# The wait for the last slot's final store moves from inside the critical section to just after it

A Trainium2 kernel in Tile, reviewed for correctness before it was run.

## The reference

~~~python
import numpy as np
def setup_inputs():
    batch, seq_len, vocab = 8, 1024, 8192
    logits = np.random.randn(batch, seq_len, vocab).astype(np.float32)
    labels = np.random.randint(0, vocab, (batch, seq_len)).astype(np.int32)
    return {
        "logits": logits,
        "labels": labels,
    }
def reference(logits: np.ndarray, labels: np.ndarray) -> np.ndarray:
    logits_max = np.max(logits, axis=-1, keepdims=True)
    exp_logits = np.exp(logits - logits_max)
    softmax = exp_logits / np.sum(exp_logits, axis=-1, keepdims=True)
    batch, seq_len, vocab = logits.shape
    one_hot = np.zeros_like(logits)
    batch_idx = np.arange(batch)[:, None]
    seq_idx = np.arange(seq_len)[None, :]
    one_hot[batch_idx, seq_idx, labels] = 1.0
    return (softmax - one_hot).astype(np.float32)
import numpy as _np_drawn
_drawn = setup_inputs
def setup_inputs():
    _np_drawn.random.seed(115843249)
    return _drawn()
~~~

## The kernel before

This version passed the check below.

~~~python
from contextlib import ExitStack
import concourse.bass as bass
import concourse.tile as tile
from concourse import mybir
from concourse._compat import with_exitstack
P = 128
G = 2
SLOTS = 3
R = SLOTS * G
@with_exitstack
def tile_cross_entropy_backward_kernel(
    ctx: ExitStack,
    tc: tile.TileContext,
    logits: bass.AP,
    labels: bass.AP,
    out: bass.AP,
):
    nc = tc.nc
    fp32 = mybir.dt.float32
    i32 = mybir.dt.int32
    i16 = mybir.dt.int16
    Act = mybir.ActivationFunctionType
    Alu = mybir.AluOpType
    x_nv = logits.flatten_outer_dims()
    o_nv = out.flatten_outer_dims()
    N, V = x_nv.shape
    T = N // P
    B = T // G
    lab_bp = labels.rearrange("a b -> (a b)").rearrange("(b q) -> b q", q=G * P)
    x_b = x_nv.rearrange("(b p j) v -> b p j v", p=P, j=G)
    o_b = o_nv.rearrange("(b p j) v -> b p j v", p=P, j=G)
    const = ctx.enter_context(tc.tile_pool(name="const", bufs=1))
    psum = ctx.enter_context(tc.tile_pool(name="psum", bufs=1, space=bass.MemoryType.PSUM))
    X = const.tile([P, SLOTS, G, V], fp32)
    lab_raw = const.tile([B, G * P], labels.dtype)
    lab_f = const.tile([B, G, P], fp32)
    ident = const.tile([B, B], fp32)
    lab = const.tile([P, G, B], fp32)
    m, s, r = (const.tile([P, T], fp32, name=n) for n in ("m", "s", "r"))
    iota = psum.tile([P, V], i16)
    lab_ps = iota[:].bitcast(fp32)[:, :T].rearrange("p (j b) -> p j b", j=G)
    with tc.tile_critical():
        sem = tc.alloc_semaphore
        got = [[sem(f"got{i}{q}") for q in range(2)] for i in range(SLOTS)]
        put = [[sem(f"put{i}{q}") for q in range(2)] for i in range(SLOTS)]
        lab_got, dve, pe, pool = (sem(n) for n in ("lab_got", "dve", "pe", "pool"))
        count = {}
        def run(engine, waits, counter, method, **operands):
            for w in waits[:-1]:
                engine.wait_ge(*w)
            instruction = getattr(engine, method)(**operands)
            for w in waits[-1:]:
                instruction._wait_ge(*w)
            step = 16 if method == "dma_start" else 1
            instruction.then_inc(counter, step)
            count[counter.name] = count.get(counter.name, 0) + step
            return counter, count[counter.name]
        w_raw = run(nc.scalar, [], lab_got, "dma_start", out=lab_raw[:], in_=lab_bp)
        w = run(nc.gpsimd, [], pool, "memset", ap=ident[:], constant=0.0)
        w_ident = run(
            nc.gpsimd, [w], pool, "affine_select",
            out=ident[:], in_=ident[:], compare_op=Alu.not_equal, fill=1.0,
            base=0, pattern=[[-1, B]], channel_multiplier=1,
        )
        made = X[:, SLOTS - 1, G - 1, :].bitcast(i16)[:, :V]
        w_made = run(
            nc.gpsimd, [], pool, "iota", out=made, pattern=[[1, V]], base=0, channel_multiplier=0
        )
        step = mybir.dt.size(labels.dtype) // 4
        lab32 = lab_raw[:].bitcast(i32).rearrange("b (p j s) -> b j p s", j=G, s=step)
        w_lab = run(nc.vector, [w_raw], dve, "tensor_copy", out=lab_f[:], in_=lab32[:, :, :, 0])
        for j in range(G):
            w = run(
                nc.tensor, [w_ident, w_lab], pe, "transpose",
                out=lab_ps[:, j, :], in_=lab_f[:, j, :], identity=ident[:],
            )
        w_turned = run(nc.vector, [w], dve, "tensor_copy", out=lab[:], in_=lab_ps)
        w_iota = run(
            nc.vector, [w_turned, w_made], dve, "tensor_scalar",
            out=iota[:].bitcast(i32), in0=made.bitcast(i32), scalar1=0, scalar2=None, op0=Alu.bitwise_or,
        )
        def per_parity(name):
            return [sem(f"{name}{j}") for j in range(G)]
        max_of, exp_of, inv_of, scl_of, sub_of = map(per_parity, ("max", "exp", "inv", "scl", "sub"))
        def slot(k):
            return X[:, k // G, k % G, :]
        def column(a, k):
            return a[:, k : k + 1]
        def load(t):
            b, j = divmod(t, G)
            k = t % R
            after = [(put[k // G][q], t // R * 16) for q in range(G)] if t >= R else []
            after = after[j : j + 1] or [w_iota] * (t == R - 1)
            run(nc.sync, after, got[k // G][j], "dma_start", out=slot(k), in_=x_b[b, :, j, :])
        def row_max(k, n):
            run(
                nc.vector, [(got[k // G][k % G], n)], max_of[k % G], "tensor_reduce",
                out=column(m, k), in_=slot(k), axis=mybir.AxisListType.X, op=Alu.max, negate=True,
            )
        def row_exp(k, n):
            run(
                nc.scalar, [(max_of[k % G], n)], exp_of[k % G], "activation", out=slot(k),
                in_=slot(k), func=Act.Exp, bias=column(m, k), scale=1.0, accum_out=column(s, k),
            )
        def invert(k, n):
            run(
                nc.vector, [(exp_of[k % G], n)], inv_of[k % G], "reciprocal",
                out=column(r, k), in_=column(s, k),
            )
        def row_scale(k, n, c=slice(0, V)):
            run(
                nc.scalar, [(inv_of[k % G], n)], scl_of[k % G], "activation", out=slot(k)[:, c],
                in_=slot(k)[:, c], func=Act.Copy, bias=0.0, scale=column(r, k),
            )
        def subtract(k, n, label, c=slice(0, V)):
            run(
                nc.vector, [(scl_of[k % G], n)], sub_of[k % G], "scalar_tensor_tensor",
                out=slot(k)[:, c], in0=iota[:, c], scalar=label, in1=slot(k)[:, c],
                op0=Alu.is_equal, op1=Alu.subtract, reverse1=True,
            )
        def store(k, n, target, c=slice(0, V)):
            run(
                nc.scalar, [(sub_of[k % G], n)], put[k // G][k % G], "dma_start",
                out=target[:, c], in_=slot(k)[:, c],
            )
        def counter(engine, first):
            reg = engine.alloc_register(f"from{first}")
            engine.reg_mov(reg, first)
            return reg
        ROUNDS = T // R
        for t in range(T):
            load(t)
        row_max(0, 16)
        row_exp(0, 1)
        done = [counter(nc.vector, q + 1) for q in range(SLOTS)]
        landed = counter(nc.vector, 16)
        with nc.vector.Fori(0, ROUNDS * SLOTS, SLOTS) as b:
            for k in range(R):
                invert(k, done[k // G])
                if k == R - 1:
                    nc.vector.reg_add(landed, landed, 16)
                row_max((k + 1) % R, landed)
                subtract(k, done[k // G], lab[:, k % G, bass.ds(b + k // G, 1)])
            for reg in done:
                nc.vector.reg_add(reg, reg, SLOTS)
        done = [counter(nc.scalar, q + 1) for q in range(SLOTS)]
        with nc.scalar.Fori(0, ROUNDS * SLOTS, SLOTS) as b:
            for k in range(R):
                row_scale(k, done[k // G])
                if k == R - 1:
                    for reg in done[: SLOTS - 1]:
                        nc.scalar.reg_add(reg, reg, SLOTS)
                row_exp((k + 1) % R, done[(k + 1) % R // G])
                target = o_b[bass.ds(b + k // G, 1), :, k % G, :]
                store(k, done[k // G], target.rearrange("o p v -> (o p) v"))
            nc.scalar.reg_add(done[-1], done[-1], SLOTS)
        for t in range(ROUNDS * R, T - 1):
            k, n = t % R, t // G + 1
            invert(k, n)
            row_max(k + 1, 16 * (ROUNDS + 1))
            row_scale(k, n)
            row_exp(k + 1, n + k % G)
            subtract(k, n, lab[:, t % G, t // G : t // G + 1])
            store(k, n, o_b[t // G, :, t % G, :])
        k, n = (T - 1) % R, B
        invert(k, n)
        for q in range(4):
            c = slice(q * V // 4, (q + 1) * V // 4)
            row_scale(k, n, c)
            subtract(k, n + q, lab[:, G - 1, B - 1 : B], c)
        half = V // 2
        store(k, n + 1, o_b[B - 1, :, G - 1, :], slice(0, half))
        store(k, n + 3, o_b[B - 1, :, G - 1, :], slice(half, V))
        stored = {}
        for t in range(T):
            stored[t % R] = stored.get(t % R, 0) + 16
        stored[k] += 16
        for q in sorted(range(R), key=lambda q: (k - q) % R):
            nc.scalar.wait_ge(put[q // G][q % G], stored[q])
_INS = ['logits', 'labels']
_OUTS = [((8, 1024, 8192), 'float32')]
def kernel(**inputs):
    import numpy as _np
    import concourse.bacc as _bacc
    import concourse.tile as _tile
    from concourse import mybir as _mybir
    from concourse.bass_utils import run_bass_kernel_spmd as _run
    nc = _bacc.Bacc("TRN2", target_bir_lowering=False, num_devices=1)
    arrays, args = {}, []
    for name in _INS:
        a = _np.ascontiguousarray(inputs[name])
        if a.dtype.kind in "iu":
            a = a.astype(_np.int64)
        arrays[f"in_{name}_dram"] = a
        args.append(nc.dram_tensor(f"in_{name}_dram", a.shape, _mybir.dt.from_np(a.dtype), kind="ExternalInput").ap())
    for i, (shape, dtype) in enumerate(_OUTS):
        dt = _mybir.dt.from_np(_np.dtype(dtype))
        args.append(nc.dram_tensor(f"out_{i}_dram", shape, dt, kind="ExternalOutput").ap())
    with _tile.TileContext(nc) as tc:
        tile_cross_entropy_backward_kernel(tc, *args)
    r = _run(nc, [arrays], core_ids=[0])
    got = tuple(r.results[0][f"out_{i}_dram"] for i in range(len(_OUTS)))
    return got[0]
~~~

## The change

The kernel streams 64 row tiles through six SBUF slots under hand-written semaphores and ends by waiting for every store. This version keeps the waits for the five older slots inside the critical section. It issues the wait for the newest store after the section closes, so that leaving the section can overlap the last transfer. The kernel still cannot end before that store has landed.

~~~diff
--- before.py
+++ after.py
@@ -174,10 +174,11 @@
         stored = {}
         for t in range(T):
             stored[t % R] = stored.get(t % R, 0) + 16
         stored[k] += 16
-        for q in sorted(range(R), key=lambda q: (k - q) % R):
+        for q in sorted(set(range(R)) - {k}, key=lambda q: (k - q) % R):
             nc.scalar.wait_ge(put[q // G][q % G], stored[q])
+    nc.scalar.wait_ge(put[k // G][k % G], stored[k])
 _INS = ['logits', 'labels']
 _OUTS = [((8, 1024, 8192), 'float32')]
 def kernel(**inputs):
     import numpy as _np
~~~

## The check

The check is the build for the chip, then a run in the instruction-level simulator with its race detector on. The run must end, and the outputs must be finite and agree with the reference within bounds. The ways it can end:

A. it passes
B. a data race: two accesses to the same memory (SBUF, PSUM or DRAM) that nothing orders
C. a semaphore race: a wait that different increments can meet, or an increment or clear that is not ordered with a wait and can change what the wait sees
D. deadlock or hang: instructions wait on each other for ever, whether the build finds the cycle, the simulator stops, or the run times out
E. NaN or inf turns up in an output or on the way
F. wrong values: finite, but they differ from the reference by more than the check allows
G. a read of memory that was never written or still holds another tile's data, or an access out of bounds
H. the build refuses the kernel: no space, an operand or instruction that the hardware rules do not allow, or a check of the builder such as low-precision accumulation
I. the chip stops the program with an error

## The review, before the run

**What changed.** With N = 8192 and V = 8192, T = 64, B = 32, R = 6 and ROUNDS = 10. The last tile uses `k = 63 % 6 = 3`, so its semaphore is `put[1][1]`. Only the place of one wait differs; no DMA, compute instruction or increment changed.

**Final counts.** Slots 0 to 3 receive 11 tiles and slots 4 and 5 receive 10. `stored` is therefore 176, 176, 176, 176, 160, 160, and `stored[k] += 16` makes slot 3 equal 192 because its last tile goes out as two half stores. The inner loop now waits on slots 2, 1, 0, 5, 4 for 176, 176, 176, 160, 160. The outer wait asks for 192, which is the full total of `put[1][1]`. It cannot pass with either half missing, and no later increment exists to overshoot it. The Trainium skill's "DMA: Bandwidth & Descriptors" says that only the full 16 per transfer proves the data landed; waiting for the total satisfies that.

**Can the count be reached?** Both half stores are issued on `nc.scalar` ahead of every final wait. They wait for `sub_of[1]` at `n + 1 = 33` and `n + 3 = 35`. The four quarter subtractions raise it from 31 through 32, 33, 34, 35. VectorE needs nothing from the final waits, so there is no cycle in source order.

**Slot reuse.** The last reuse of slot 3 is `load(63)`, which waits for `put[1][1] >= 160`, ten earlier stores. The final halves can be issued only after that load has fed the chain, so they cannot satisfy its wait early. Unchanged.

**Memory still in flight at section exit.** The last half stores may still be reading `X[:, 1, 1, :]` when the section closes. Nothing allocates or writes SBUF afterwards; the pools simply close. DRAM `out` is written once per row and half, and nothing reads it on chip.

**Python scope.** `put`, `k` and `stored` are function locals and survive the `with`. `k` is still 3, because the comprehension and lambda use `q`.

**Doubtful place: `nc.scalar.wait_ge(put[k // G][k % G], stored[k])` outside the section.** It is now an ordinary instruction under Tile's scheduler, with no tile operand and no recorded dependency. Three things could go wrong.

- Hoisting: if it were placed before the section, ScalarE would wait for 192 from stores it has not issued, and hang. The section comes earlier in program order, nothing precedes it, its tiles all have free single-buffer slots, and the ready heap goes by priority. It should be placed first, and ScalarE's queue then keeps the wait behind the stores.
- Semaphore lifetime: the semaphores come from `tc.alloc_semaphore`, called on the context. If they were cleared or released at section exit, the pending increments would race the clear, or 192 would never be seen. If they live until the context ends, the wait precedes the tail drain and barrier on ScalarE, so any later clear is ordered.
- Handling of a manual wait: the builder might refuse it outside a critical section, or drop its condition when it assigns its own waits. No shown line says it does either.

**Other areas.** The label transpose, the iota in PSUM, the exp, the scaling and the one-hot subtraction are byte-for-byte the passing version. Shapes, bounds, space and numerics are unchanged.

The least trust belongs to that one outer wait. Source order, counts and the tail barrier all support it; the remaining risk is how Tile treats it.

A 0.52, B 0.05, C 0.13, D 0.14, E 0.01, F 0.02, G 0.01, H 0.11, I 0.01

Forecast: A

## The result

The version deadlocked.

~~~text
DeadlockException: Deadlock detected!
  line 200, in kernel: with _tile.TileContext(nc) as tc:
~~~

## The repair

A later version passed the same check. Against the failing version:

~~~diff
--- before.py
+++ after.py
@@ -39,7 +39,7 @@
     m, s, r = (const.tile([P, T], fp32, name=n) for n in ("m", "s", "r"))
     iota = psum.tile([P, V], i16)
     lab_ps = iota[:].bitcast(fp32)[:, :T].rearrange("p (j b) -> p j b", j=G)
-    with tc.tile_critical():
+    with tc.tile_critical(sync_engine=mybir.EngineType.DVE):
         sem = tc.alloc_semaphore
         got = [[sem(f"got{i}{q}") for q in range(2)] for i in range(SLOTS)]
         put = [[sem(f"put{i}{q}") for q in range(2)] for i in range(SLOTS)]
@@ -132,9 +132,14 @@
             load(t)
         row_max(0, 16)
         row_exp(0, 1)
-        done = [counter(nc.vector, q + 1) for q in range(SLOTS)]
-        landed = counter(nc.vector, 16)
-        with nc.vector.Fori(0, ROUNDS * SLOTS, SLOTS) as b:
+        for t in range(R):
+            k, n = t % R, t // G + 1
+            invert(k, n)
+            row_max((k + 1) % R, 16 * ((t + 1) // R + 1))
+            subtract(k, n, lab[:, t % G, t // G : t // G + 1])
+        done = [counter(nc.vector, SLOTS + q + 1) for q in range(SLOTS)]
+        landed = counter(nc.vector, 32)
+        with nc.vector.Fori(SLOTS, ROUNDS * SLOTS, SLOTS) as b:
             for k in range(R):
                 invert(k, done[k // G])
                 if k == R - 1:
@@ -170,14 +175,14 @@
             subtract(k, n + q, lab[:, G - 1, B - 1 : B], c)
         half = V // 2
         store(k, n + 1, o_b[B - 1, :, G - 1, :], slice(0, half))
-        store(k, n + 3, o_b[B - 1, :, G - 1, :], slice(half, V))
         stored = {}
         for t in range(T):
             stored[t % R] = stored.get(t % R, 0) + 16
-        stored[k] += 16
-        for q in sorted(set(range(R)) - {k}, key=lambda q: (k - q) % R):
-            nc.scalar.wait_ge(put[q // G][q % G], stored[q])
-    nc.scalar.wait_ge(put[k // G][k % G], stored[k])
+        for q in sorted(range(R), key=lambda q: (k - q) % R):
+            nc.tensor.wait_ge(put[q // G][q % G], stored[q])
+        nc.scalar.wait_ge(sub_of[k % G], n + 3)
+    last = nc.scalar.dma_start(out=o_b[B - 1, :, G - 1, half:], in_=slot(k)[:, half:])
+    tc.declare_no_dep(last.ins, f"I-{int(last.ins.name[2:]) + 9}", reason="ordered by the section's own semaphores")
 _INS = ['logits', 'labels']
 _OUTS = [((8, 1024, 8192), 'float32')]
 def kernel(**inputs):
~~~

## Which parts matter

Each of these was run through the same check:

- the repair without its part at lines 42 to 42 (from `with tc.tile_critical():`) of the failing version: passed the check
- the repair without its part at lines 135 to 137 (from `done = [counter(nc.vector, q + 1) for q in range(SLOTS)]`) of the failing version: passed the check
- only the part of the repair at lines 177 to 180 (from `stored[k] += 16`) of the failing version: failed with a data race ("RaceCondition: Single-core race (core 0) / WRITE(out_0_dram) without proper synchronization with prior op WRITE(out_0_dram) that updates put11 to 192, but this WRITE only waited on put11 >= 160. Both are SDMA packets (numbered per (queue, engine) ring, over the whole run, in the order their producers registered them): prior is packets on HWDGE queue of Activation (qActDynamicHW) engines 0,1,2,3,4,5,6,7,8,9,10,11,12,13,14,15 (#65 on engine 0); current is packets on HWDGE queue of Activation (qActDynamicHW) engines 0,1,2,3,4,5,6,7,8,9,10,11,12,13,14,15 (#6")
- the repair without its part at lines 173 to 173 (from `store(k, n + 3, o_b[B - 1, :, G - 1, :], slice(half, V))`) of the failing version: failed with a data race ("RaceCondition: Single-core race (core 0) / WRITE(out_0_dram) without proper synchronization with prior op WRITE(out_0_dram) that updates put11 to 192, but this WRITE only waited on put11 >= 160. Both are SDMA packets (numbered per (queue, engine) ring, over the whole run, in the order their producers registered them): prior is packets on HWDGE queue of Activation (qActDynamicHW) engines 0,1,2,3,4,5,6,7,8,9,10,11,12,13,14,15 (#65 on engine 0); current is packets on HWDGE queue of Activation (qActDynamicHW) engines 0,1,2,3,4,5,6,7,8,9,10,11,12,13,14,15 (#6")
- only the part of the repair at lines 42 to 42 (from `with tc.tile_critical():`) of the failing version: deadlocked, as before
- only the part of the repair at lines 135 to 137 (from `done = [counter(nc.vector, q + 1) for q in range(SLOTS)]`) of the failing version: deadlocked, as before

## Why

**The fault.** The cause is `nc.scalar.wait_ge(put[k // G][k % G], stored[k])` written after the `with tc.tile_critical():` block. The failing version differs from the passing one only in this: the wait on `put[1][1]` left the section. The other five waits stayed inside on ScalarE, as before. No store, count or compute instruction changed.

**The arithmetic is not at fault.** Slot 3 carries tiles 3, 9, ..., 63, which is eleven tiles. Ten of them are full stores and the last is two halves, so `put[1][1]` ends at 12 × 16 = 192, and `stored[k]` is 192. If ScalarE runs the wait after its stores, the wait can be met.

**Where the tool stopped.** The message points at `with _tile.TileContext(nc) as tc:`. It does not point at the later line `r = _run(nc, [arrays], core_ids=[0])`. Scheduling happens on leaving that context, so the deadlock was found while the kernel was being built, before the call that runs it.

**How it most likely comes about.** Inside the section the written order is kept as one unit. Outside it, an instruction's place depends on priority and recorded dependencies among other things, and such dependencies come from accesses to tiles and DRAM tensors, for example. The wait names a semaphore and a number and touches no tile. No tile access ties it to the section whose stores raise `put[1][1]`.

One reading fits. The build cannot see the section's increments as able to meet an outside wait. No output shown confirms it.

**What removes it.** The hunk at lines 177 to 180 deletes the outer wait. It waits for all six `put` semaphores inside the section on `nc.tensor`. It also issues the last half store after the section with `last = nc.scalar.dma_start(...)`. That store names `slot(k)[:, half:]` and `out`, so it is not a bare hand-written wait, and its completion no longer needs one.

Taken alone, this hunk got past the deadlock and failed with a data race. `store(k, n + 3, ...)` was still in the section, so the second half of the last rows was written twice. The inner store takes `put11` to 192. The outer one is ordered only behind 160, the ten stores that `load(63)` waits for.

Deleting the inner store at line 173 is therefore the needed partner of the move. The move got past the deadlock without it. With it gone, slot 3 totals 160 + 16 = 176, which is `stored[k]` without the `+= 16`.

**What has nothing to do with it.** `sync_engine=mybir.EngineType.DVE` and the peeled first VectorE round can each be dropped and the check still passes. Each alone leaves the deadlock. Dropping both while keeping the other two parts was not run.

**Cure or silence.** For the deadlock it is a cure, because the wait outside the section is gone. The data order of the last store rests on `nc.scalar.wait_ge(sub_of[k % G], n + 3)`, which is 35, the last quarter subtraction, on the engine that issues the store. `tc.declare_no_dep` discards a dependency, and no run takes it out by itself, so its need is not settled.

The smallest cure was run: the version before the change, with the wait inside the section, passed.

## On a chip

The build stopped, so nothing shown reaches a chip. If the wait were emitted ahead of the section on ScalarE, the kernel would hang there, since the code issues every store to `put[1][1]` from ScalarE; if it were emitted after, the counts in the code say the wait would be met. Which order would have been emitted is not shown.

## The review in hindsight

The review found the right line, called it the place of least trust, and listed the hang as its first danger, but gave D only 0.14 and forecast A.

The step that the forecast leaned on is "The section comes earlier in program order, nothing precedes it, its tiles all have free single-buffer slots, and the ready heap goes by priority. It should be placed first". It treated source order and priority as if they were an ordering edge. The review had just written that the wait has "no tile operand and no recorded dependency", and that should have weakened the argument: ready work without an edge may be reordered.

It did raise the builder's handling of a manual wait, but as a refusal or a dropped condition. It did not ask whether the build could account for a wait whose increments all lie inside an atomic section, which is the reading above. Comparing the two versions shows the exposure: every other hand-written wait is inside `with tc.tile_critical():`, and this one alone is outside.

The counts (192, 176, 160), the slot-reuse argument and the Python scope were right.

## What to carry to other kernels

When a change moves a hand-written semaphore wait out of a critical section, ask what orders it after the increments it needs. Correct counts and source order did not save this one: the build reported a deadlock. Two forms passed here: the wait kept in the section with its increments, and the last store itself moved out, with a ScalarE wait on `sub_of` ahead of it inside the section. In either form, check what orders the data before the store and what waits for its completion. When an instruction is moved out of a section, also check that its old copy is gone, since here the leftover store became a data race on the output.
